# A change to a kernel

A Trainium2 kernel in Tile. Each change is traced through the code before it is run; then its result is given, and at the end why.

## The inputs

From the reference program:

~~~python
D_MODEL = 1024
BATCH = 1
SEQ = 128
DEPTH = 1
DEC_BATCH = 1
DEC_SEQ = 1024
PAST_LEN = 128
GRID_W = 64
NH_M = 4
DH_M = D_MODEL // NH_M
D_MLSTM = NH_M * DH_M
CHUNK = 64
N_Q = 8
N_KV = 2
G_Q = N_Q // N_KV
DH_A = 128
D_ATT_Q = N_Q * DH_A
D_ATT_KV = N_KV * DH_A
N_FREQ = DH_A // 4
ROPE_BASE = 10000.0
D_FF = 4 * D_MODEL
Q_BLOCK = 128
EPS = 1e-6
ALPHA = (2 * DEPTH) ** 0.25
BETA = (8 * DEPTH) ** -0.25
SPLITS = (D_MLSTM, D_MLSTM, D_MLSTM, D_MLSTM, 4 * NH_M, D_ATT_Q, D_ATT_KV, D_ATT_KV, D_MODEL, D_MODEL)
D_IN = sum(SPLITS)
kernel_name = 'hybrid_mlstm_gqa_dit_step'
_first_inputs = setup_inputs
_narrow_inputs = setup_inputs
~~~

The reference program's inputs, by name, type and shape:

~~~text
x_prompt: float32 [1, 128, 1024]
x_sample: float32 [1, 1024, 1024]
cache_k: float32 [1, 1, 128, 2, 128]
cache_v: float32 [1, 1, 128, 2, 128]
state_C: float32 [1, 1, 2, 4, 256, 256]
state_n: float32 [1, 1, 2, 4, 256]
state_m: float32 [1, 1, 2, 4]
c: float32 [1, 1024]
c_ctx: float32 [1024]
w_mod: float32 [1, 1024, 6144]
b_mod: float32 [1, 6144]
w_in: float32 [1, 1024, 7696]
b_gates: float32 [1, 16]
mlstm_norm_g: float32 [1, 1024]
q_norm_g: float32 [1, 128]
k_norm_g: float32 [1, 128]
w_bm: float32 [1, 1024, 1024]
w_ba: float32 [1, 1024, 1024]
w_out: float32 [1, 1024, 1024]
ln1_g: float32 [1, 1024]
ln1_b: float32 [1, 1024]
w_up: float32 [1, 1024, 4096]
w_down: float32 [1, 4096, 1024]
ln2_g: float32 [1, 1024]
ln2_b: float32 [1, 1024]
~~~

## The kernel

This version passes the check below. Parts that the changes do not touch are left out, as marked.

~~~python
from contextlib import ExitStack
import numpy as np
import concourse.bass as bass
import concourse.tile as tile
from concourse import mybir
from concourse._compat import with_exitstack
F32 = mybir.dt.float32
F32R = mybir.dt.float32r
AF = mybir.ActivationFunctionType
ALU = mybir.AluOpType
AX = mybir.AxisListType
D = 1024
KT = 8
NT = 9
NS = 8
TB = 384
NTB = 3
NFB = 16
SORD = (0, 1, 2, 6, 7, 8, 3, 4, 5)
NH = 4
DH = 256
DFF = 4096
EPS = 1e-6
ALPHA = 2.0 ** 0.25
NEG = -1e30
RESERVE = 26.0
PRIME = 8
QM, KM, VM, OM, GT, QA, KA, VA, GM, GA = 0, 1024, 2048, 3072, 4096, 4112, 5136, 5392, 5648, 6672
# ... lines 29 to 37 left out
):
    nc = tc.nc
    PSUM = bass.MemoryType.PSUM
    w_mod, w_in, w_bm, w_ba, w_out, w_up, w_down = (
        a[0] for a in (w_mod, w_in, w_bm, w_ba, w_out, w_up, w_down)
    )
    def pool(stack, name, bufs=1, **kw):
        return stack.enter_context(tc.tile_pool(name=name, bufs=bufs, reuse_waits="tile", **kw))
    def f(ap):
        return ap.bitcast(F32)
    cst = pool(ctx, "cst")
    tp = pool(ctx, "tp", 6)
    wp = pool(ctx, "wp", 4)
    rp = pool(ctx, "rp", 2)
    dr = pool(ctx, "dr", 1, space=bass.MemoryType.DRAM)
    def load(out, in_):
        nc.sync.dma_start(out=out, in_=in_)
    def store(out, in_):
        nc.sync.dma_start(out=out, in_=in_)
    def split(hi, lo, src):
        nc.scalar.activation(out=hi, in_=src, func=AF.Copy)
        nc.vector.tensor_tensor(out=lo, in0=src, in1=f(hi), op=ALU.subtract)
    def mm3(out, terms, start=True, stop=True):
        n = len(terms)
        for i, ((ah, al), (bh, bl)) in enumerate(terms):
            nc.tensor.matmul(out, lhsT=ah, rhs=bh, start=start and i == 0, stop=False)
            nc.tensor.matmul(out, lhsT=ah, rhs=bl, start=False, stop=False)
            nc.tensor.matmul(out, lhsT=al, rhs=bh, start=False, stop=stop and i == n - 1)
    def mm3g(out, terms, step, cost):
        n = len(terms)
        for i in range(0, n, step):
            mm3(out, terms[i:i + step], i == 0, i + step >= n)
            yield cost * step * 3
    def wslot(views, shape, wpool=None, tag="w"):
        raw = rp.tile([128, 1024], F32, tag="raw", name="raw")
        rv = raw[:].rearrange("p (k n) -> p k n", n=shape)
        for c0, ap in views:
            load(rv[:, :, c0:c0 + ap.shape[2]], ap)
        wpool = wpool or wp
        hi = wpool.tile([128, 1024], F32R, tag=tag + "h", name="wh")
        lo = wpool.tile([128, 1024], F32R, tag=tag + "l", name="wl")
        split(hi[:], lo[:], raw[:])
        return hi[:].rearrange("p (k n) -> p k n", n=shape), lo[:].rearrange("p (k n) -> p k n", n=shape)
    def kview(w):
        return w.rearrange("(k p) n -> p k n", p=128)
    def w_token(w, cols):
        v = kview(w)
        slots = []
        for q in range(4):
            views, c0 = [], 0
            for a, n in cols:
                views.append((c0, v[:, 2 * q:2 * q + 2, a:a + n]))
                c0 += n
            slots.append(wslot(views, 512))
        return [(slots[k // 2][0][:, k % 2, :], slots[k // 2][1][:, k % 2, :]) for k in range(KT)]
    def w_pair(w, a):
        v = kview(w)
        slots = [wslot([(0, v[:, 4 * q:4 * q + 4, a:a + 256])], 256) for q in range(2)]
        return [[(slots[k // 4][0][:, k % 4, 128 * m:128 * m + 128],
                  slots[k // 4][1][:, k % 4, 128 * m:128 * m + 128]) for k in range(KT)] for m in range(2)]
    def t_alloc():
        hi = tp.tile([128, KT, TB], F32R, tag="t", name="th")
        lo = tp.tile([128, KT, TB], F32R, tag="t", name="tl")
        return hi, lo
    def t_cols(t, k, s):
        o = (s % 3) * 128
        return t[0][:, k, o:o + 128], t[1][:, k, o:o + 128]
    ident = cst.tile([128, 128], F32, name="ident")
    sel = cst.tile([128, 2], F32, name="sel")
    mask = cst.tile([128, 2, 128], F32, name="mask")
    modT = cst.tile([128, 48, 2], F32, name="modT")
    sc1p = cst.tile([128, 8, 2], F32, name="sc1p")
    sc2p = cst.tile([128, 8, 2], F32, name="sc2p")
    bmT = cst.tile([128, 48], F32, name="bmT")
    silu = cst.tile([128, KT, 32], F32, name="silu")
    mgn = cst.tile([128, 24], F32, name="mgn")
    mg = mgn[:, 0:8]
    gq = cst.tile([128, 128], F32, name="gq")
    gk = cst.tile([128, 128], F32, name="gk")
    tmA = cst.tile([128, NT, 4, 4], F32, name="tmA")
    tmW = cst.tile([128, NT, 2, 4], F32, name="tmW")
    dec = cst.tile([128, 2, 4, NT], F32, name="dec")
    mhalf = cst.tile([128, 4], F32, name="mhalf")
    nc.gpsimd.memset(mhalf[:], -0.5)
    gmod = dr.tile([2, 2, 1024], F32, name="gmod")
    def mod_finish(n, ps, mmt, psx, tagx, brow, half=None):
# ... lines 124 to 127 left out
        if n // 2 in (2, 5):
            row = psx.tile([128, 512], F32, tag=tagx, name="modrow")
# ... lines 130 to 132 left out
        else:
            nb = w // 128
            b0 = a // 128
            mt = psx.tile([128, 4, 2], F32, tag=tagx, name="modt")
# ... lines 137 to 142 left out
    def xrow(s):
        return x_sample[0, 128 * s:128 * s + 128, :] if s < NS else x_prompt[0]
# ... lines 145 to 148 left out
    fmp = pool(stf, "fmp", 3, side="right")
# ... lines 150 to 152 left out
    def gtile(shape=(128, 512)):
        return psg.tile(list(shape), F32, tag="g", name="g")
    def ttile(shape):
        return ps1.tile(list(shape), F32, tag="t", bufs=1, name="pt")
    def modulate(dst, s, srct, scp, sh0, tt):
        g = 0 if s < NS else 1
        for b in range(2):
# ... lines 160 to 172 left out
    def ctile(shape):
        tag, bufs = (("kv", 2), ("t", 1), ("kv", 2))[rot[0] % 3]
        rot[0] += 1
        return ps1.tile(list(shape), F32, tag=tag, bufs=bufs, name="pc")
    kvd = [[dr.tile([128, 514], F32, name=f"kvd{h}_{s}") for s in range(NT)] for h in range(NH)]
    qd = [[dr.tile([128, 2, TB], F32, name=f"qd{h}_{b}") for b in range(NTB)] for h in range(NH)]
    hmd = [[dr.tile([128, 2, 128], F32, name=f"hmd{h}_{s}") for s in range(NT)] for h in range(NH)]
    ud = dr.tile([2, 2, 4, 1152], F32, name="ud")
    dd = dr.tile([2, 4, NT], F32, name="dd")
    qTd = [[dr.tile([128, 4, 128], F32, name=f"qTd{j}_{s}") for s in range(NT)] for j in range(2)]
    kTd = [dr.tile([128, 2, 128], F32, name=f"kTd{s}") for s in range(NT)]
    vd = [dr.tile([128, 256], F32, name=f"vd{s}") for s in range(NT)]
    gad = {nm: [[dr.tile([128, 2, TB], F32, name=f"{nm}{p}_{b}") for b in range(NTB)] for p in range(4)]
           for nm in ("om", "gm", "ga")}
    pad = [[dr.tile([128, 2, TB], F32, name=f"pa{p}_{b}") for b in range(NTB)] for p in range(4)]
    y0d = [dr.tile([128, D], F32, name=f"y0d{s}") for s in range(3)]
    x1d = [dr.tile([128, D], F32, name=f"x1d{s}") for s in range(NT)]
    bsd = [[dr.tile([128, 2, 258], F32, name=f"bs{h}_{s}") for s in range(NS)] for h in range(NH)]
    C512, C384 = 0.2135, 0.16
    def proj_kv(h):
        w = w_token(w_in, [(KM + 256 * h, 256), (VM + 256 * h, 256)])
        yield 0
        for s in range(NT):
            g = gtile()
            yield from mm3g(g[:], [(t_cols(hT[s // 3], k, s), w[k]) for k in range(KT)], 2, C512)
            kv = stgs[-1].tile([128, 514], F32, tag="kv", name="kvs")
            nc.vector.tensor_copy(out=kv[:, 0:512], in_=g[:])
            nc.gpsimd.memset(kv[:, 512:513], 1.0)
            nc.gpsimd.memset(kv[:, 513:514], 0.0)
            store(kvd[h][s][:], kv[:])
    def proj_pair(a, dst):
        w = w_pair(w_in, a)
        yield 0
        for b in range(NTB):
            for m in range(2):
                g = gtile()
                yield from mm3g(g[:, 0:TB], [(w[m][k], (hT[b][0][:, k, :], hT[b][1][:, k, :])) for k in range(KT)], 2, C384)
                st = fmp.tile([128, TB], F32, tag="fm", name="fm")
                nc.vector.tensor_copy(out=st[:], in_=g[:, 0:TB])
                store(dst[b][:, m, :], st[:])
    def mod_late(n, half):
        a = 512 * n + 256 * half
        ps = gtile((128, 256))
        for q in range(2):
            raw = rp.tile([128, 1024], F32, tag="raw", name="raw")
            rv = raw[:].rearrange("p (k n) -> p k n", n=256)
            load(rv, wm[:, 4 * q:4 * q + 4, a:a + 256])
            for k in range(4):
                nc.tensor.matmul(ps[32 * k:32 * k + 32, :], lhsT=silu[:, 4 * q + k, :], rhs=rv[:, k, :], start=q == 0, stop=q == 1)
            yield 0.5
        brow = None
        if n // 2 in (2, 5):
            brow = stgs[-1].tile([128, 514], F32, tag="kv", name="brow")[0:2, 0:256]
            load(brow, b_mod[0, a:a + 256].partition_broadcast(2))
        mmt = stgs[-1].tile([128, 514], F32, tag="kv", name="mmt")[:, 0:256]
        nc.vector.tensor_copy(out=mmt, in_=ps[:])
        yield 0
        yield 0
        mod_finish(n, None, mmt, ps1, "t", brow, half)
    def run(gen):
        for _ in gen:
            pass
    hT = [t_alloc() for _ in range(NTB)]
    gw = ctx.enter_context(ExitStack())
    gwp = pool(gw, "gwp", 1)
    wgr = gwp.tile([128, KT, 16], F32, name="wgr")
    wgh = gwp.tile([128, KT, 4, 32], F32R, name="wgh")
    wgl = gwp.tile([128, KT, 4, 32], F32R, name="wgl")
    IG = gwp.tile([36, 1152], F32, name="IG")
    FF = gwp.tile([36, 1152], F32, name="FF")
    bg = gwp.tile([128, 1], F32, name="bg")
    m0 = gwp.tile([36, 1], F32, name="m0")
# ... lines 245 to 248 left out
    def gate_mm(g, b, ks, start, stop):
        mm3(g[:, 0:TB], [((wgh[:, k, :, :].rearrange("p g r -> p (g r)"), wgl[:, k, :, :].rearrange("p g r -> p (g r)")),
                          (hT[b][0][:, k, :], hT[b][1][:, k, :])) for k in ks], start, stop)
    with ExitStack() as s0:
        p0 = pool(s0, "p0", 1)
        cT = p0.tile([128, 2, KT], F32, name="cT")
        load(cT[:, 0, :], c.rearrange("b (p k) -> p (b k)", k=KT))
        load(cT[:, 1, :], c_ctx.rearrange("(p k) -> p k", k=KT))
        sg = p0.tile([128, 2, KT], F32, name="sg")
# ... lines 258 to 260 left out
        bml = p0.tile([72, 128], F32, name="bml")
        def mod_load(n, q):
            ch = p0.tile([128, 4, 512], F32, tag="ch", bufs=4, name="ch")
            load(ch[:], wm[:, 4 * q:4 * q + 4, 512 * n:512 * n + 512])
            return ch
        def mod_mm(n, chs):
            ps = ps1.tile([128, 512], F32, tag="kv", bufs=2, name="pm")
            for q in range(2):
                for k in range(4):
                    nc.tensor.matmul(ps[32 * k:32 * k + 32, :], lhsT=silu[:, 4 * q + k, :], rhs=chs[q][:, k, :],
                                     start=q == 0, stop=q == 1)
            mmt = p0.tile([128, 4, 128], F32, tag="hf", bufs=2, name="mmt")[:].rearrange("p a b -> p (a b)")
            mod_finish(n, ps, mmt, ps1, "t", None)
# ... lines 274 to 281 left out
        for j, src in enumerate((0, 8, 4, 12)):
# ... lines 283 to 292 left out
        wz = p0.tile([128, D], F32, tag="xt", bufs=2, name="wz")[:].rearrange("p (k j r) -> p k j r", k=KT, j=4)
        nc.gpsimd.memset(wz, 0.0)
        for j, src in enumerate((0, 8, 4, 12)):
            nc.gpsimd.tensor_copy(out=wz[:, :, j, 0:4], in_=wgr[:, :, src:src + 4])
        split(wgh[:], wgl[:], wz)
        xT = p0.tile([128, 4, 1152], F32, name="xT")
        for s in range(NT):
            g = 0 if s < NS else 1
            o = (s % 3) * 128
            if s % 2:
                xt = p0.tile([128, D], F32, tag="xt", bufs=2, name="xt")
            else:
                xt = rp.tile([128, D], F32, tag="raw", name="xt")
# ... lines 306 to 310 left out
            hf = p0.tile([128, 4, 128], F32, tag="hf", bufs=2, name="hf")
# ... lines 312 to 325 left out
        go = ps1.tile([128, 2, 512], F32, tag="o", bufs=1, name="go")
        gs = ps1.tile([128, 512], F32, tag="s", bufs=1, name="gs")
# ... lines 328 to 334 left out
        for b in range(NTB):
            cuts = ((0, TB, 0),) if b < 2 else ((0, 256, 0), (256, TB, 1))
            for k in range(4, KT):
                hf = p0.tile([128, 4, 128], F32, tag="hf", bufs=2, name="hf")[:].rearrange("p a b -> p (a b)")
# ... lines 339 to 352 left out
    with ExitStack() as sg_:
        gp = pool(sg_, "gp", 1)
        T1 = gp.tile([36, 1152], F32, name="T1")
        BB = gp.tile([36, 1152], F32, name="BB")
        MM = gp.tile([36, 1152], F32, name="MM")
        MI = gp.tile([36, NT], F32, name="MI")
        K1 = gp.tile([128, 1152], F32, name="K1")
        K2 = gp.tile([64, 1152], F32, name="K2")
        UW = gp.tile([36, 2, 1152], F32, name="UW")
# ... lines 362 to 378 left out
        def cv(ap):
            return ap.rearrange("p (c t) -> p c t", t=128)
# ... lines 381 to 392 left out
        for d in range(2):
            store(o_m[0, 0, d].rearrange("(p o) -> p o", o=1), MM[32 * d:32 * d + 4, 1151:1152])
        def nat(dst, r, op):
            op(dst[r:r + 4, :], slice(0, 4), slice(0, 1152))
        def rows(src, dst, r0, op):
            op(dst[r0:r0 + 4], src[0:4, :])
            op(dst[r0 + 32:r0 + 36, 0:1024][:, ::-1], src[32:36, 0:1024])
            op(dst[r0 + 32:r0 + 36, 1024:1152][:, ::-1], src[32:36, 1024:1152])
        def ex(scale):
            return lambda o, i: nc.scalar.activation(out=o, in_=i, func=AF.Exp, scale=scale)
        nc.vector.tensor_tensor(out=cv(T1[:]), in0=cv(BB[:]), in1=MI[:].unsqueeze(2).to_broadcast([36, NT, 128]), op=ALU.add)
        rows(T1, UW[:, 1, :], 0, ex(1.0))
        decs = gp.tile([36, NT], F32, name="decs")
# ... lines 406 to 433 left out
    def mt(shape, tag, bufs=1, dt_=F32):
        return mp.tile(list(shape), dt_, tag=tag, bufs=bufs, name=tag)
    def load_kv(h, s):
        kv = mt([128, 514], "kvt", 2)
        load(kv[:], kvd[h][s][:])
        vh, vl = mt([128, 258], "vh", 2, F32R), mt([128, 258], "vl", 2, F32R)
        split(vh[:], vl[:], kv[:, 256:514])
        return kv, (vh, vl)
    def kv_update(kv, v, h, s, d):
        wk = mt([128, 256], "wk")
        nc.vector.tensor_scalar(wk[:], kv[:, 0:256], tmW[:, s, d, h:h + 1], None, ALU.mult)
        wh, wl = mt([128, 256], "wkh", 2, F32R), mt([128, 256], "wkl", 2, F32R)
        split(wh[:], wl[:], wk[:])
        out = []
        for m in range(2):
            ps = ps1.tile([128, 512], F32, tag="kv", bufs=2, name="kvp")
            sl = slice(128 * m, 128 * m + 128)
            mm3(ps[:, 0:258], [((wh[:, sl], wl[:, sl]), (v[0][:], v[1][:]))])
            out.append(ps)
        return out
    def load_state(dst, h, d):
        load(dst[:, :, 0:256], state_C[0, 0, d, h].rearrange("(k p) e -> p k e", p=128))
        nc.gpsimd.tensor_copy(out=dst[:, :, 256:257], in_=mgn[:, 8 + 8 * d + 2 * h:10 + 8 * d + 2 * h].unsqueeze(2))
        nc.gpsimd.memset(dst[:, :, 257:258], 0.0)
    def mlstm(h):
# ... lines 459 to 493 left out
        def finish_h(s, hs):
            pt = ttile([128, 2, 128])
            for m in range(2):
                nc.tensor.transpose(pt[:, m, :], hs[:, 128 * m:128 * m + 128], ident[:])
            ho = mt([128, 2, 128], "ho", 2)
            for m in range(2):
                nc.scalar.activation(out=ho[:, m, :], in_=pt[:, m, :], func=AF.Copy, scale=mg[:, 2 * h + m:2 * h + m + 1])
            store(hmd[h][s][:], ho[:])
# ... lines 502 to 504 left out
        for s in range(NT):
# ... lines 506 to 509 left out
            sp = ps1.tile([128, 512], F32, tag="s", bufs=1, name="sp")
# ... lines 511 to 516 left out
            if sample:
# ... lines 518 to 522 left out
                qh, ql = mt([128, 2, 2, 128], "qh", 1, F32R), mt([128, 2, 2, 128], "ql", 1, F32R)
                split(qh[:], ql[:], qw[:])
                sts = []
                for nm, src in (("f", fw), ("b", bw)):
                    th, tl = mt([128, 2, 258], "sth" + nm, 1, F32R), mt([128, 2, 258], "stl" + nm, 1, F32R)
                    split(th[:], tl[:], src[:])
                    sts.append((th, tl))
            yield 1
            if pend is not None:
                finish_h(*pend)
            if s + 1 < NT:
                nxt_in = first(s + 1)
                yield 1
            op = ps1.tile([128, 2, 512], F32, tag="o", bufs=1, name="op")
# ... lines 537 to 545 left out
            ha = mt([128, 256], "ha")
            nc.scalar.activation(out=ha[:], in_=op[:, 0, 0:256], func=AF.Copy, scale=r[:, 0:1])
            hs = mt([128, 256], "hs", 2)
            nc.vector.scalar_tensor_tensor(out=hs[:], in0=op[:, 1, 0:256], scalar=r[:, 1:2], in1=ha[:], op0=ALU.mult, op1=ALU.add)
# ... lines 550 to 556 left out
            if sample:
                if s < NS - 1:
                    ps = kv_update(kv, v, h, s, 0)
                    nxt = mt([128, 2, 258], "st", 3)
                    for m in range(2):
                        nc.vector.scalar_tensor_tensor(out=nxt[:, m, :], in0=fw[:, m, :], scalar=dec[:, 0, h, s:s + 1],
                                                       in1=ps[m][:, 0:258], op0=ALU.mult, op1=ALU.add)
                    fw = nxt
                    yield 1
            else:
                for d in range(2):
                    ps = kv_update(kv, v, h, s, d)
                    fin = mt([128, 2, 258], "st", 3)
                    for m in range(2):
                        nc.scalar.activation(out=fin[:, m, :], in_=ps[m][:, 0:258], func=AF.Copy)
                    store(o_C[0, 0, d, h].rearrange("(k p) e -> p k e", p=128), fin[:, :, 0:256])
                    nc.gpsimd.tensor_copy(out=mgn[:, 8 + 8 * d + 2 * h:10 + 8 * d + 2 * h], in_=fin[:, :, 256])
                    yield 1
            pend = (s, hs)
        if h == NH - 1:
            pt = ttile([16, 128])
            nc.tensor.transpose(pt[:], mgn[:, 8:24], ident[:])
            no = mt([16, 128], "no")
            nc.vector.tensor_copy(out=no[:], in_=pt[:])
            store(o_n[0, 0].rearrange("d h (k p) -> (d h k) p", p=128), no[:])
        finish_h(*pend)
        yield 1
    def qk_prep(ps, nh, gain, s, dst, cache_out=None):
        n = nh * 128
        xq = mt([128, 4, 128], "xq", 4)
        nc.scalar.activation(out=xq[:, 0:nh, :], in_=ps[:, 0:n], func=AF.Copy)
        xq = xq[:, 0:nh, :]
        ss = mt([128, 4], "qss", 2)
# ... lines 590 to 595 left out
        nc.vector.tensor_tensor(out=xq, in0=xq, in1=gain[:].unsqueeze(1).to_broadcast([128, nh, 128]), op=ALU.mult)
        if cache_out is not None:
            store(cache_out, xq)
        if s < NS:
            cs = mt([128, 2, 128], "cs", 2)
# ... lines 601 to 611 left out
        def fin():
            pt = ttile([128, 4, 128])
            for i in range(nh):
                nc.tensor.transpose(pt[:, i, :], xq[:, i, :], ident[:])
            qs = mt([128, 4, 128], "qs")
            nc.scalar.activation(out=qs[:, 0:nh, :], in_=pt[:, 0:nh, :], func=AF.Copy)
            store(dst, qs[:, 0:nh, :])
        return fin
    def tok_prep(cols, each):
        w = w_token(w_in, [(cols, 512)])
        yield 0
        fin = []
        for s in range(NT):
            g = gtile()
            gen = mm3g(g[:], [(t_cols(hT[s // 3], k, s), w[k]) for k in range(KT)], 2, C512)
            for i, t in enumerate(gen):
                yield t
                if i == 3 and len(fin) == 2:
                    fin.pop(0)()
            fin.append(each(g, s))
        late.extend(fin)
    def proj_q(j):
        yield from tok_prep(QA + 512 * j, lambda g, s: qk_prep(g, 4, gq, s, qTd[j][s][:]))
    def kva(g, s):
        va = mt([128, 256], "va", 1)
        nc.scalar.activation(out=va[:], in_=g[:, 256:512], func=AF.Copy)
        store(vd[s][:], va[:])
        if s == NS:
            store(o_cv[0, 0].rearrange("t h d -> t (h d)"), va[:])
        return qk_prep(g, 2, gk, s, kTd[s][:], o_ck[0, 0] if s == NS else None)
    FT, FP = 9 * 24 * C512, 6 * 24 * C384
    done = set()
    late = []
    def filler():
        mods = [mod_late(n, half) for n in range(4, 12) for half in range(2)]
        jobs = []
        for h in range(1, NH):
            jobs += [(proj_kv(h), 36), (proj_pair(QM + 256 * h, qd[h]), 24)]
            jobs += [(tok_prep(KA, kva), 36), (proj_q(0), 36), (proj_q(1), 36)][h - 1:h]
        for nm, a in (("om", OM), ("gm", GM), ("ga", GA)):
            jobs += [(proj_pair(a + 256 * p, gad[nm][p]), 24) for p in range(4)]
        for i, (j, n) in enumerate(jobs):
            if i == 0:
                next(j)
            md = None
            nx = jobs[i + 1][0] if i + 1 < len(jobs) else None
            for c, t in enumerate(j):
                if c == n - PRIME and nx is not None:
                    next(nx)
                if c in (5, 11) and late:
                    late.pop(0)()
                yield t
                if c == 8 and mods:
                    md = mods.pop(0)
                if c >= 8 and c % 2 and md is not None:
                    x = next(md, None)
                    if x is None:
                        md = None
                    else:
                        yield x
            while late and nx is None:
                late.pop(0)()
            done.add(i)
        for m in mods:
            yield from m
        nc.vector.tensor_scalar(sc2p[:], modT[:, 32:40, :], 1.0, None, ALU.add)
    fill = filler()
    left = [6 * FT + 15 * FP - RESERVE]
    def pull(t):
        while t > 0:
            x = next(fill, None)
            if x is None:
                return
            t -= x
            left[0] -= x
    units = NH * (7 + 1 + 9 * 4)
    for h in range(NH):
        while h and 3 * h - 2 not in done:
            pull(0.1)
        for _ in mlstm(h):
            pull(left[0] / max(units, 1))
            units -= 1
    st1.close()
    st2 = ctx.enter_context(ExitStack())
    ps2 = pool(st2, "ps2", 1, space=PSUM)
    ap_ = pool(st2, "ap", 1)
    haT = []
    def at(shape, tag, bufs=1, dt_=F32):
        return ap_.tile(list(shape), dt_, tag=tag, bufs=bufs, name=tag)
    def t2(shape):
        return psg.tile(list(shape), F32, tag="g", name="t2")
    KH = at([128, 2, 1152], "kh", 1, F32R)
    KL = at([128, 2, 1152], "kl", 1, F32R)
    VH = at([128, NT, 256], "vh", 1, F32R)
    VL = at([128, NT, 256], "vl", 1, F32R)
    def prologue():
        for g in range(2):
# ... lines 709 to 713 left out
            for j in range(2):
                sl = slice(512 * g, 512 * g + 512)
                split(KH[:, j, sl].rearrange("p (s t) -> p s t", t=128), KL[:, j, sl].rearrange("p (s t) -> p s t", t=128),
                      kv[:, :, j, :])
        ck = at([128, 1152], "pe", 2)
# ... lines 719 to 721 left out
        for j in range(2):
            nc.tensor.transpose(pt[:, j, :], ck[:, 128 * j:128 * j + 128], ident[:])
        split(KH[:, :, 1024:1152], KL[:, :, 1024:1152], pt[:])
        for g in range(3):
            vf = at([128, 1152], "pe", 2)
# ... lines 727 to 730 left out
            yield 3
            split(VH[:, 3 * g:3 * g + 3, :], VL[:, 3 * g:3 * g + 3, :], vv)
        pf = at([128, 1152], "pe", 2)
        load(pf[:, 0:256], kTd[NS][:].rearrange("p j t -> p (j t)"))
        load(pf[:, 256:512], vd[NS][:])
        yield 3
        pkv.extend([wp.tile([128, 1024], F32R, tag="wh", name="pkh"), wp.tile([128, 1024], F32R, tag="wl", name="pkl")])
        split(pkv[0][:, 0:512], pkv[1][:, 0:512], pf[:, 0:512])
    pkv = []
    def gsplit(hi, lo, src):
        nc.gpsimd.tensor_copy(out=hi, in_=src)
        nc.gpsimd.tensor_tensor(out=lo, in0=src, in1=f(hi), op=ALU.subtract)
    def haT_out(hq, c0, pv):
        done_, n = 0, pv.shape[1]
        while done_ < n:
            b, o = divmod(c0 + done_, TB)
            w = min(n - done_, TB - o)
            split(haT[b][0][:, hq, o:o + w], haT[b][1][:, hq, o:o + w], pv[:, done_:done_ + w])
            done_ += w
    def load_q(hq, s0, n):
        q = at([128, 2, 128], "qf", 2)
        for i in range(n):
            load(q[:, i, :], qTd[hq // 4][s0 + i][:, hq % 4, :])
        return q
    qblk, pblk, pexp = {}, {}, {}
    units = [(b, hq, i) for b in range(4) for hq in range(8) for i in range(2)]
    def att_s(u):
# ... lines 758 to 764 left out
        sa = ps2.tile([128, 2, 512], F32, tag="sa", bufs=2, name="sa")
        sb = ps2.tile([128, 512], F32, tag="sb", bufs=1, name="sb")
        for ch in (2, 0, 1):
            sl = slice(ch * TB, ch * TB + TB)
            out = sb[:, 0:TB] if ch == 2 else sa[:, ch, 0:TB]
            mm3(out, [((qh[:], ql[:]), (KH[:, j, sl], KL[:, j, sl]))])
        nm = at([128, 2], "nm", 3)
        rs = at([128, 2], "rs", 3)
        pe = at([128, 1152], "pe", 2)
        nc.vector.tensor_reduce(nm[:, 1:2], sb[:, 0:TB], AX.X, ALU.max, negate=True)
        nc.vector.tensor_reduce(nm[:, 0:1], sa[:, :, 0:TB], AX.XY, ALU.max, negate=True)
        nc.vector.tensor_tensor(out=nm[:, 0:1], in0=nm[:, 0:1], in1=nm[:, 1:2], op=ALU.min)
        nc.scalar.activation(out=pe[:, 768:1152], in_=sb[:, 0:TB], func=AF.Exp, bias=nm[:, 0:1], accum_out=rs[:, 1:2])
        nc.scalar.activation(out=pe[:, 0:768].rearrange("p (c n) -> p c n", n=TB), in_=sa[:, :, 0:TB], func=AF.Exp,
                             bias=nm[:, 0:1], accum_out=rs[:, 0:1])
        nc.vector.tensor_tensor(out=rs[:, 0:1], in0=rs[:, 0:1], in1=rs[:, 1:2], op=ALU.add)
        nc.vector.reciprocal(out=rs[:, 0:1], in_=rs[:, 0:1])
        nc.gpsimd.tensor_scalar(pe[:], pe[:], rs[:, 0:1], 1.0, ALU.mult, ALU.mult)
        pexp[u] = pe
    def att_t(u, g):
        b, hq, i = units[u]
        if i == 0:
            pblk[u // 2, g] = (at([128, 3, 256], "ph", 6, F32R), at([128, 3, 256], "pl", 6, F32R))
        hi, lo = pblk[u // 2, g]
        pt = t2([128, 3, 128])
        for k in range(3):
            kt = 3 * g + k
            nc.tensor.transpose(pt[:, k, :], pexp[u][:, kt * 128:kt * 128 + 128], ident[:])
        split(hi[:, :, i * 128:i * 128 + 128], lo[:, :, i * 128:i * 128 + 128], pt[:])
    def att_v(n):
        b, hq, _ = units[2 * n]
        j = hq // 4
        pv = ps2.tile([128, 512], F32, tag="v", bufs=1, name="pv")
        for kt in range(NT):
            hi, lo = pblk[n, kt // 3]
            sl = slice(128 * j, 128 * j + 128)
            mm3(pv[:, 0:256], [((VH[:, kt, sl], VL[:, kt, sl]), (hi[:, kt % 3, :], lo[:, kt % 3, :]))], kt == 0, kt == NT - 1)
            yield
        haT_out(hq, 256 * b, pv[:, 0:256])
        yield
    def att_prompt(j):
        raw = rp.tile([128, 1024], F32, tag="raw", name="pq")
        qf, pe = raw[:, 0:512], raw[:, 512:1024]
        load(qf, qTd[j][NS][:].rearrange("p h t -> p (h t)"))
        qh = wp.tile([128, 1024], F32R, tag="wh", name="pqh")[:, 0:512]
        ql = wp.tile([128, 1024], F32R, tag="wl", name="pql")[:, 0:512]
        gsplit(qh, ql, qf)
        yield
        sp = t2([128, 4, 128])
        for i in range(4):
            sl = slice(128 * i, 128 * i + 128)
            mm3(sp[:, i, :], [((qh[:, sl], ql[:, sl]), (pkv[0][:, 128 * j:128 * j + 128], pkv[1][:, 128 * j:128 * j + 128]))])
        nm = at([128, 4], "pnm", 2)
        rs = at([128, 4], "prs", 2)
        nc.vector.tensor_reduce(nm[:], sp[:], AX.X, ALU.max, negate=True)
        for i in range(4):
            nc.scalar.activation(out=pe[:, 128 * i:128 * i + 128], in_=sp[:, i, :], func=AF.Exp, bias=nm[:, i:i + 1],
# ... lines 822 to 829 left out
        hi, lo = pkv[0][:, 512:1024], pkv[1][:, 512:1024]
# ... lines 831 to 837 left out
    def prompt_all():
        for j in range(2):
            yield from att_prompt(j)
    def step(gen, n):
        for _ in range(n):
            if gen is not None:
                next(gen, None)
# ... lines 845 to 851 left out
    haT.extend(t_alloc() for _ in range(NTB))
    pr = prompt_all()
    NU = len(units)
# ... lines 855 to 881 left out
    def dt_(shape, tag, bufs=1, ty=F32):
        return dp.tile(list(shape), ty, tag=tag, bufs=bufs, name=tag)
    def g3t(shape=(128, 512)):
        return ps3.tile(list(shape), F32, tag="g", name="g3")
    def t3(shape):
        return ps3t.tile(list(shape), F32, tag="t", name="t3")
    def resident(w, feature, qs=range(8)):
        v = kview(w)
        out = []
        for q in qs:
            wpl = wp if q < 4 else xw
            if feature:
                p, half = q // 2, q % 2
                out.append(wslot([(0, v[:, 4 * half:4 * half + 4, 256 * p:256 * p + 256])], 256, wpl))
            else:
                half, kq = q // 4, q % 4
                out.append(wslot([(0, v[:, 2 * kq:2 * kq + 2, 512 * half:512 * half + 512])], 512, wpl))
        return out
    def feat(ws, m, k):
        hi, lo = ws[2 * (m // 2) + k // 4]
        c0 = 128 * (m % 2)
        return hi[:, k % 4, c0:c0 + 128], lo[:, k % 4, c0:c0 + 128]
    def make_hmo(b, t, hs=range(NH)):
        for h in hs:
            om = dt_([128, 2, TB], "m", 8)
            hm = dt_([128, 2, TB], "m", 8)
            load(om[:], gad["om"][h][b][:])
            for i in range(3):
                load(hm[:, :, 128 * i:128 * i + 128], hmd[h][3 * b + i][:])
            nc.scalar.activation(out=om[:], in_=om[:], func=AF.Sigmoid)
            nc.vector.tensor_tensor(out=om[:], in0=om[:], in1=hm[:], op=ALU.mult)
            split(t[0][:, 2 * h:2 * h + 2, :], t[1][:, 2 * h:2 * h + 2, :], om[:])
    def x_alloc():
        return (t2x.tile([128, KT, TB], F32R, tag="x", name="xh"), t2x.tile([128, KT, TB], F32R, tag="x", name="xl"))
# ... lines 916 to 932 left out
    for b in range(NTB):
        mg_ = mrg[b]
        for p in range(4):
# ... lines 936 to 946 left out
            if b + 1 < NTB:
                make_hmo(b + 1, hmo[b + 1], (p,))
    def ln_stats(st, mk):
        mv = mk([128, 2], "bmv", 2)
        nc.vector.bn_aggr(out=mv[:], in_=st[:].rearrange("p a b -> p (a b)"))
        rs = mk([128, 1], "brs", 2)
        nc.gpsimd.tensor_scalar(rs[:], mv[:, 1:2], EPS, None, ALU.add)
        nc.gpsimd.tensor_tensor(out=rs[:], in0=rs[:], in1=mhalf[:, 0:1], op=ALU.pow)
        return mv, rs
    def layer_norm(y, mk, gain, bias):
        st = mk([128, 2, 6], "bst", 2)
        for i in range(2):
            nc.vector.bn_stats(out=st[:, i, :], in_=y[:, 512 * i:512 * i + 512])
        mv, rs = ln_stats(st, mk)
        nc.vector.scalar_tensor_tensor(out=y, in0=y, scalar=mv[:, 0:1], in1=gain, op0=ALU.subtract, op1=ALU.mult)
        nc.vector.scalar_tensor_tensor(out=y, in0=y, scalar=rs[:], in1=bias, op0=ALU.mult, op1=ALU.add)
    x1s = {}
    def modulate2(s, tt=None):
        if s // 3 not in h2T:
            h2T[s // 3] = t_alloc()
        hf = dt_([128, KT, 128], "m", 8)
        modulate(hf, s, x1s[s], sc2p, 24, tt or t3)
        o = (s % 3) * 128
        split(h2T[s // 3][0][:, :, o:o + 128], h2T[s // 3][1][:, :, o:o + 128], hf[:])
# ... lines 971 to 1025 left out
    def residual(mk, acc_s, s, g2):
        nc.vector.tensor_tensor(out=acc_s, in0=acc_s, in1=g2, op=ALU.mult)
        for half in range(2):
            cs = slice(512 * half, 512 * half + 512)
            x1 = mk([128, 512], "x1", 2)
            load(x1[:], x1d[s][:, cs])
            nc.vector.scalar_tensor_tensor(out=acc_s[:, cs], in0=x1[:], scalar=ALPHA, in1=acc_s[:, cs], op0=ALU.mult, op1=ALU.add)
    def finish(mk, acc_s, s, l2, nmu, rs, centred, n):
        out = y_sample[0, 128 * s:128 * s + 128, :] if s < NS else y_prompt[0]
        w = D // n
        for i in range(n):
            cs = slice(w * i, w * i + w)
            y = acc_s[:, cs]
            if not centred:
                nc.scalar.activation(out=y, in_=y, func=AF.Identity, bias=nmu[:])
            nc.vector.scalar_tensor_tensor(out=y, in0=y, scalar=rs[:], in1=l2[0][:, cs], op0=ALU.mult, op1=ALU.mult)
            nc.vector.tensor_tensor(out=y, in0=y, in1=l2[1][:, cs], op=ALU.add)
            store(out[:, cs], y)
    def stats_dve(mk, st):
        mv, rs = ln_stats(st, mk)
        nmu = mk([128, 1], "nmu", 2)
        nc.vector.tensor_scalar(nmu[:], mv[:, 0:1], -1.0, None, ALU.mult)
        return nmu, rs, False
    def stats_act(mk, y, jk):
        sm, nmu, ss, rs = (mk([128, 1], nm, n) for nm, n in (("sm", 1), ("nmu", 2), ("sq", 1), ("brs", 2)))
        nc.scalar.activation(out=jk, in_=y, func=AF.Copy, accum_out=sm[:])
        nc.gpsimd.tensor_scalar(nmu[:], sm[:], -1.0 / D, None, ALU.mult)
        nc.scalar.activation(out=y, in_=y, func=AF.Identity, bias=nmu[:])
        nc.scalar.activation(out=jk, in_=y, func=AF.Square, accum_out=ss[:])
        nc.gpsimd.tensor_scalar(rs[:], ss[:], 1.0 / D, EPS, ALU.mult, ALU.add)
        nc.gpsimd.tensor_tensor(out=rs[:], in0=rs[:], in1=mhalf[:, 0:1], op=ALU.pow)
        return nmu, rs, True
    def down_w(fbs):
        return [wslot([(0, wdv[:, 2 * fb + m:2 * fb + m + 1, :])], 1024) for fb in fbs for m in range(2)]
    def down(mk, acc, toks, fbs, parts, ws, g2, l2, late):
# ... lines 1061 to 1064 left out
        for n, (i, s) in enumerate(toks):
# ... lines 1066 to 1070 left out
            for half in range(2):
                cs = slice(512 * half, 512 * half + 512)
                g = psd.tile([128, 512], F32, tag="d", bufs=4, name="d4")
# ... lines 1074 to 1092 left out
    def load_l2(l2):
        load(l2[0], ln2_g[0].partition_broadcast(128))
        load(l2[1], ln2_b[0].partition_broadcast(128))
    s4a = ctx.enter_context(ExitStack())
    fa = pool(s4a, "fa", 1)
    def fat(shape, tag, bufs=1, ty=F32):
        return (fs if tag in "rx" else fa).tile(list(shape), ty, tag=tag, bufs=bufs, name=tag)
    def up_plain(fb, each):
# ... lines 1101 to 1103 left out
        for m in range(2):
            g = ps4.tile([128, 512], F32, tag="u", name="u4")
# ... lines 1106 to 1113 left out
    def last_mod():
        if late_:
            modulate2(late_.pop())
# ... lines 1117 to 1120 left out
    dacc = [[psa.tile([128, 512], F32, tag=f"a{i}{h}", name=f"pa{i}{h}") for h in range(2)] for i in range(3)]
    T0 = (0, 1, 2)
    def down_bank(fb, a, ws, each):
        for i in range(3):
            ts_ = slice(128 * i, 128 * i + 128)
            for half in range(2):
                cs = slice(512 * half, 512 * half + 512)
                mm3(dacc[i][half][:], [((a[0][:, m, ts_], a[1][:, m, ts_]), (w[0][:, 0, cs], w[1][:, 0, cs]))
                                       for m, w in enumerate(ws)], fb == 0, fb == NFB - 1)
            if each:
                each(i)
    nxt = up_plain(1, lambda: None)
    modulate2(SORD[-1], lambda shape: ps4.tile(list(shape), F32, tag="u", name="u4"))
# ... lines 1134 to 1136 left out
    for nm in ("s2", "s3", "a22"):
        acts[nm] = tuple(tf.tile([128, 4, TB], F32R, tag=nm + e, name="tf" + nm + e) for e in "hl")
    s4t = ctx.enter_context(ExitStack())
    tt4 = pool(s4t, "tt4", 1, side="right")
    forms = act_forms(lambda shape, tag: tt4.tile(list(shape), F32, tag=tag, name=tag))
    def some_forms():
        next(forms, None)
    for fb in range(NFB - 2):
        down_bank(fb, a, down_w([fb]), None)
        a, nxt = nxt, up_plain(fb + 2, some_forms)
    for _ in forms:
# ... lines 1148 to 1151 left out
    def fft(shape, tag, bufs=1, ty=F32):
        return (fs if tag in "rx" else ff).tile(list(shape), ty, tag=tag, bufs=bufs, name=tag)
# ... lines 1154 to 1156 left out
    ORDER = ("a11", "a22", "a12", "s2", "s1", "s3", "s4")
    BANK = "xyxpzpz"
    uf = tp.tile([128, 6, 512], F32R, tag="t", name="uf")
    ab = tp.tile([128, 4, 768], F32R, tag="t", name="ab")
    cnt = [0]
    def up_forms(fb):
        raw = []
        for kh in range(2):
            t = rp.tile([128, 1024], F32, tag="raw", name="raw") if fb else fft([128, 1024], "raw", 2)
# ... lines 1166 to 1168 left out
        a11, a21 = raw[0][:, :, 0:128], raw[0][:, :, 128:256]
        a12, a22 = raw[1][:, :, 0:128], raw[1][:, :, 128:256]
        tmp = [wp.tile([128, 1024], F32R, tag="w" + e, name="wt" + e)[:] for e in "hl"]
        tmp = [f(t[:, 512 * i:512 * i + 512]).rearrange("p (k n) -> p k n", n=128) for t in tmp for i in range(2)]
        def comb(i, x, y, op):
            nc.gpsimd.tensor_tensor(out=tmp[i], in0=x, in1=y, op=op)
            return tmp[i]
        def form(src):
            j = cnt[0] % 3
            cnt[0] += 1
            hi, lo = (uf[:, j + 3 * e, :].rearrange("p (k n) -> p k n", n=128) for e in range(2))
            split(hi, lo, src)
            return hi, lo
        s1 = comb(0, a21, a22, ALU.add)
        s2 = comb(1, s1, a11, ALU.subtract)
# ... lines 1184 to 1188 left out
        s3 = comb(2, a11, a21, ALU.subtract)
        yield form(s3)
        s4 = comb(3, a12, s2, ALU.subtract)
        yield form(s4)
    def up_begin(fb):
        gen = up_forms(fb)
        return gen, [next(gen) for _ in range(3)]
    y0 = [fft([128, D], "y0", 3) for _ in T0]
    def out0_bank(s):
        for half in range(2):
            cs = slice(512 * half, 512 * half + 512)
            nc.vector.tensor_tensor(out=y0[s][:, cs], in0=dacc[s][half][:], in1=g2a[:, cs], op=ALU.mult)
        store(y0d[s][:], y0[s][:])
    def out0(s):
        y = ft([128, D], "g2")
        load(y[:], y0d[s][:])
        st = ft([128, 2, 6], "bst", 2)
        def halves(src, fn):
            for half in range(2):
                cs = slice(512 * half, 512 * half + 512)
                t = ft([128, 512], "x1", 2)
                load(t[:], src[:, cs] if src is x1d[s] else src[0, cs].partition_broadcast(128))
                fn(y[:, cs], t[:], half)
        def first(yc, t, half):
            nc.vector.scalar_tensor_tensor(out=yc, in0=t, scalar=ALPHA, in1=yc, op0=ALU.mult, op1=ALU.add)
            nc.vector.bn_stats(out=st[:, half, :], in_=yc)
# ... lines 1215 to 1227 left out
    aa = [fp.tile([128, 2, 768], F32R, tag="aa" + e, name="aa" + e) for e in "hl"]
    aa = ((aa[0][:], aa[1][:]), (ab[:, 0:2, :], ab[:, 2:4, :]))
    def ft(shape, tag, bufs=1, ty=F32):
        return (fs if tag in ("r", "x", "u1", "u2") else ar).tile(list(shape), ty, tag=tag, bufs=bufs, name=tag)
    def half_out(a, m, b, src):
        r = ft([128, TB], "r", 2)[:]
        nc.scalar.activation(out=r, in_=src, func=AF.Relu)
        nc.scalar.activation(out=r, in_=r, func=AF.Square)
        sl = slice(b * TB, b * TB + TB)
        split(a[0][:, m, sl], a[1][:, m, sl], r)
    def up_halves(pre, a, each):
        gen, w = pre
        bank, u = {}, {}
        def tmp(nm):
            u[nm] = ft([128, 512], "x", 2)[:, 0:TB] if nm in "vw" else ft([128, TB], nm)[:]
            return u[nm]
        def tsum(out, x, y):
            nc.vector.tensor_tensor(out=out, in0=x, in1=y, op=ALU.add)
        for j, nm in enumerate(ORDER):
            fresh = BANK[j] not in bank
            if fresh:
                bank[BANK[j]] = (psd.tile([128, 512], F32, tag=BANK[j], name="p" + BANK[j]) if BANK[j] in "pz" else
                                 ps4.tile([128, 512], F32, tag="u", name="u4"))
# ... lines 1251 to 1277 left out
    LATE = (8, 3)
# ... lines 1279 to 1282 left out
    acc = ar.tile([128, 6, D], F32, name="acc")
    for fb in range(NFB - 2):
        nxt = up_halves(pre, aa[(fb + 1) % 2], lambda: None)
# ... lines 1286 to 1294 left out
    def some1():
        if todo:
            i, s = todo.pop(0)
            residual(ft, acc[:, i, :], s, g2s[:])
    nxt = up_halves(pre, aa[1], some1)
    l2 = tp.tile([128, 3, D], F32, tag="t", name="l2")
# ... lines 1301 to 1304 left out
_INS = ['x_prompt', 'x_sample', 'cache_k', 'cache_v', 'state_C', 'state_n', 'state_m', 'c', 'c_ctx',
        'w_mod', 'b_mod', 'w_in', 'b_gates', 'mlstm_norm_g', 'q_norm_g', 'k_norm_g', 'w_bm', 'w_ba', 'w_out',
        'ln1_g', 'ln1_b', 'w_up', 'w_down', 'ln2_g', 'ln2_b']
_OUTS = [((1, 128, 1024), 'float32'), ((1, 1024, 1024), 'float32'), ((1, 1, 128, 2, 128), 'float32'),
# ... lines 1309 to 1328 left out
def kernel(**inputs):
# ... lines 1330 to 1335 left out
    for name, a in [(k, inputs[k]) for k in _INS] + _constants():
        a = np.ascontiguousarray(a)
        arrays[f"in_{name}_dram"] = a
        args.append(nc.dram_tensor(f"in_{name}_dram", a.shape, _mybir.dt.from_np(a.dtype), kind="ExternalInput").ap())
    for i, (shape, dtype) in enumerate(_OUTS):
        dt = _mybir.dt.from_np(np.dtype(dtype))
        args.append(nc.dram_tensor(f"out_{i}_dram", shape, dt, kind="ExternalOutput").ap())
# ... lines 1343 to 1347 left out
~~~

## The check

Each version is built for the chip and then run in the instruction-level simulator with its race detector on. The run must end, and the outputs must be finite and agree with the reference within bounds. A version can fail by a data race, a semaphore race, a deadlock, NaN or inf, wrong values, a read of memory that it has not written, or a refusal by the build. The simulator fills memory that was never written with NaN and refuses most reads of bytes that still belong to an earlier tile. Tile gives a tile its slot at its first write; tiles of one tag take their slots in the order in which the code first writes them, while other ready work may be reordered; a deadlock over slots is found when the kernel is built.

## Change 1, to the kernel above

~~~diff
--- before.py
+++ after.py
@@ -642,14 +642,15 @@
     FT, FP = 9 * 24 * C512, 6 * 24 * C384
     done = set()
     late = []
+    gpairs = [(a + 256 * p, gad[nm][p]) for nm, a in (("om", OM), ("gm", GM), ("ga", GA)) for p in range(4)]
+    NPL, RES = 5, 12.0
     def filler():
         mods = [mod_late(n, half) for n in range(4, 12) for half in range(2)]
         jobs = []
         for h in range(1, NH):
             jobs += [(proj_kv(h), 36), (proj_pair(QM + 256 * h, qd[h]), 24)]
             jobs += [(tok_prep(KA, kva), 36), (proj_q(0), 36), (proj_q(1), 36)][h - 1:h]
-        for nm, a in (("om", OM), ("gm", GM), ("ga", GA)):
-            jobs += [(proj_pair(a + 256 * p, gad[nm][p]), 24) for p in range(4)]
+        jobs += [(proj_pair(a, dst), 24) for a, dst in gpairs[:NPL]]
         for i, (j, n) in enumerate(jobs):
             if i == 0:
                 next(j)
@@ -661,7 +662,7 @@
                 if c in (5, 11) and late:
                     late.pop(0)()
                 yield t
-                if c == 8 and mods:
+                if (c == 8 or c == 20 and n == 36) and mods and md is None:
                     md = mods.pop(0)
                 if c >= 8 and c % 2 and md is not None:
                     x = next(md, None)
@@ -676,7 +677,7 @@
             yield from m
         nc.vector.tensor_scalar(sc2p[:], modT[:, 32:40, :], 1.0, None, ALU.add)
     fill = filler()
-    left = [6 * FT + 15 * FP - RESERVE]
+    left = [6 * FT + (3 + NPL) * FP - RES]
     def pull(t):
         while t > 0:
             x = next(fill, None)
@@ -692,6 +693,151 @@
             pull(left[0] / max(units, 1))
             units -= 1
     st1.close()
+    sts_ = ctx.enter_context(ExitStack())
+    psS = pool(sts_, "psS", 2, space=PSUM)
+    sp_ = pool(sts_, "sp", 1)
+    tS = {nm: tuple(sp_.tile([128, 4, TB], F32R, name="tS" + nm + e) for e in "hl") for nm in ("s1", "s2", "s3", "a22")}
+    tS["a11"] = tuple(t[:, 0:4, :] for t in hT[1])
+    tS["a12"] = tuple(t[:, 4:8, :] for t in hT[1])
+    tS["s4"] = tuple(t[:, 4:8, :] for t in hT[2])
+    ufS = sp_.tile([128, 6, 512], F32R, name="ufS")
+    cntS = [0]
+    def sft(nm, w=TB):
+        return sp_.tile([128, w], F32, tag=nm, name="S" + nm)
+    def t_formsS():
+        src = {"a11": tS["a11"], "b12": tuple(t[:, 0:4, :] for t in hT[2]), "a12": tS["a12"], "s4": tS["s4"]}
+        for k in range(4):
+            full = []
+            for nm, t in src.items():
+                d = sft("f" + nm)
+                nc.vector.tensor_tensor(out=d[:], in0=f(t[0][:, k, :]), in1=f(t[1][:, k, :]), op=ALU.add)
+                full.append(d)
+                yield
+            b11, b12, b21, b22 = full
+            t3 = sft("ft3")
+            for dst, x, y, nm in ((t3, b22, b12, "s3"), (b11, b12, b11, "s1"), (b22, b22, b11, "s2"), (b21, b21, b22, "a22")):
+                nc.vector.tensor_tensor(out=dst[:], in0=x[:], in1=y[:], op=ALU.subtract)
+                split(tS[nm][0][:, k, :], tS[nm][1][:, k, :], dst[:])
+                yield
+    wiv = kview(w_in)
+    def prepS(a):
+        raws, slots = [], []
+        for q in range(2):
+            raw = rp.tile([128, 1024], F32, tag="raw", name="raw")
+            rv = raw[:].rearrange("p (k n) -> p k n", n=256)
+            load(rv, wiv[:, 4 * q:4 * q + 4, a:a + 256])
+            hi = wp.tile([128, 1024], F32R, tag="wh", name="wh")
+            lo = wp.tile([128, 1024], F32R, tag="wl", name="wl")
+            split(hi[:], lo[:], raw[:])
+            raws.append(rv)
+            slots.append(tuple(t[:].rearrange("p (k n) -> p k n", n=256) for t in (hi, lo)))
+        return raws, slots
+    def combS(raws):
+        a11, a21 = raws[0][:, :, 0:128], raws[0][:, :, 128:256]
+        a12, a22 = raws[1][:, :, 0:128], raws[1][:, :, 128:256]
+        c = {}
+        for nm, x, y, op in (("s1", a21, a22, ALU.add), ("s2", "s1", a11, ALU.subtract), ("s3", a11, a21, ALU.subtract),
+                             ("s4", a12, "s2", ALU.subtract)):
+            t = sft("c" + nm, 512)[:].rearrange("p (k n) -> p k n", n=128)
+            nc.gpsimd.tensor_tensor(out=t, in0=c[x] if isinstance(x, str) else x, in1=c[y] if isinstance(y, str) else y, op=op)
+            c[nm] = t
+        return c
+    def plainS(slots, dst):
+        for m in range(2):
+            g = gtile()
+            w = [tuple(t[:, k % 4, 128 * m:128 * m + 128] for t in slots[k // 4]) for k in range(KT)]
+            yield from mm3g(g[:, 0:TB], [(w[k], (hT[0][0][:, k, :], hT[0][1][:, k, :])) for k in range(KT)], 2, C384)
+            st = fmp.tile([128, TB], F32, tag="fm", name="fm")
+            nc.scalar.activation(out=st[:], in_=g[:, 0:TB], func=AF.Copy)
+            store(dst[0][:, m, :], st[:])
+    def formS(src):
+        j = cntS[0] % 3
+        cntS[0] += 1
+        hi, lo = (ufS[:, j + 3 * e, :].rearrange("p (k n) -> p k n", n=128) for e in range(2))
+        split(hi, lo, src)
+        return hi, lo
+    def begin_forms(c):
+        return {nm: formS(c[nm]) for nm in ("s2", "s1", "s3")}
+    def halvesS(slots, c, w, dst, each):
+        w["a11"] = tuple(t[:, :, 0:128] for t in slots[0])
+        w["a12"] = tuple(t[:, :, 0:128] for t in slots[1])
+        w["a22"] = tuple(t[:, :, 128:256] for t in slots[1])
+        bank, u = {}, {}
+        def out(m, b):
+            st = fmp.tile([128, TB], F32, tag="fm", name="fm")
+            u["out"] = (st, dst[1 + b][:, m, :])
+            return st[:]
+        def done_out():
+            store(u["out"][1], u["out"][0][:])
+        def tsum(o, x, y):
+            nc.vector.tensor_tensor(out=o, in0=x, in1=y, op=ALU.add)
+            return o
+        for j, nm in enumerate(("a11", "a22", "a12", "s2", "s1", "s3", "s4")):
+            b = "xyxpzpz"[j]
+            fresh = b not in bank
+            if fresh:
+                bank[b] = psS.tile([128, 512], F32, tag=b if b in "pz" else "u", bufs=1 if b in "pz" else 2, name="S" + b)
+            o = bank[b][:, 0:TB]
+            (wh, wl), (bh, bl) = w[nm], tS[nm]
+            for k in range(4):
+                for i, (x, y) in enumerate(((wh, bh), (wh, bl), (wl, bh))):
+                    nc.tensor.matmul(o, lhsT=x[:, k, :], rhs=y[:, k, :], start=fresh and k == 0 and i == 0,
+                                     stop=k == 3 and i == 2, skip_group_check=True)
+            if j in (0, 1, 4):
+                t = u[j] = sft("uwwwv"[j])[:]
+                nc.scalar.activation(out=t, in_=o, func=AF.Copy)
+            elif j == 2:
+                nc.scalar.activation(out=out(0, 0), in_=o, func=AF.Copy)
+                done_out()
+            elif j == 3:
+                u[3] = tsum(sft("u2")[:], u[0], o)
+                w["s4"] = formS(c["s4"])
+            elif j == 5:
+                tsum(u[0], u[0], o)
+                tsum(out(1, 1), u[0], u[4])
+                done_out()
+                tsum(out(1, 0), u[0], u[1])
+                done_out()
+            else:
+                tsum(out(0, 1), u[3], o)
+                done_out()
+            each(j)
+    spairs = gpairs[NPL:11]
+    n = len(spairs)
+    preps = [prepS(spairs[0][0])]
+    comb = combS(preps[0][0])
+    fw_ = begin_forms(comb)
+    build = t_formsS()
+    def building(gen):
+        for _ in gen:
+            next(build, None)
+            next(build, None)
+    building(fill)
+    preps.append(prepS(spairs[1][0]))
+    for i in range(2):
+        building(plainS(preps[i][1], spairs[i][1]))
+    run(build)
+    for i in range(n):
+        nxt = {}
+        def each(j):
+            if j == 3:
+                if i + 1 < n:
+                    nxt["c"] = combS(preps[i + 1][0])
+            elif j == 5 and i + 2 < n:
+                preps.append(prepS(spairs[i + 2][0]))
+            elif j == 5 and i + 2 == n:
+                nxt["fill"] = proj_pair(*gpairs[11])
+            elif j == 6 and i + 1 < n:
+                nxt["w"] = begin_forms(nxt["c"])
+        halvesS(preps[i][1], comb, fw_, spairs[i][1], each)
+        if "fill" in nxt:
+            fill = nxt["fill"]
+            next(fill)
+        if i + 1 < n:
+            comb, fw_ = nxt["c"], nxt["w"]
+            if i:
+                run(plainS(preps[i + 1][1], spairs[i + 1][1]))
+    sts_.close()
     st2 = ctx.enter_context(ExitStack())
     ps2 = pool(st2, "ps2", 1, space=PSUM)
     ap_ = pool(st2, "ap", 1)
~~~

### Trace

1. The hunks, in order.
   - Hunk 1: adds `gpairs` (12 entries), `NPL, RES = 5, 12.0`, and queues only `gpairs[:5]` as filler jobs.
   - Hunk 2: a mod is also popped at `c == 20` of 36-step jobs, guarded by `md is None`. It touches psg "g", rp "raw", the "kv" tag and ps1 "t".
   - Hunk 3: `left` now starts from `6 * FT + (3 + NPL) * FP - RES`.
   - Hunk 4: after `st1.close()` come pools `psS` (PSUM tags u, p, z) and `sp_`, the tiles `tS` and `ufS`, scratch tags, the wh/wl/raw tags, and writes of `gad`. `fill` is then rebound.

2. Are all 12 pairs covered? `gpairs[:5]` is om0 to om3 and gm0. `spairs = gpairs[5:11]` is gm1 to gm3 and ga0 to ga2, so n = 6. `gpairs[11]` is ga3, built by `proj_pair` at i = 4. For the six, `plainS` writes `dst[0]` and `halvesS` writes `dst[1 + b]`. plainS runs for 0 and 1 in the first loop, then for i+1 = 2..5 at i = 1..4. Each pair gets it exactly once.

3. Do the mods finish before ps1 closes? A mod takes five `next` calls: c = 9, 11, 13, 15, 17, the last returning None. The second pop at 20 runs at 21 to 29. The six 36-step jobs give 12 and the three early pairs give 3, so the sixteenth is popped in om0, job 9 of 14. Total filler work is 6·46.1 + 8·23.04 + 16 ≈ 477. The start value of `left` is ≈ 449, so about 28 units remain at `st1.close()`: a short tail of om3, plus gm0. The margin over om0 is about three pairs. The two `late` closures of proj_q(1) pop at c = 5 and 11 of om0. `mlstm` is partly left out, so its yield count rests on `units`.

4. Can the second mod tie up "g" or "kv"? The shift from 8 to 20 is a multiple of the four steps per token tile. The mod's PSUM tile again lies between two gtiles, and in the `proj_kv` jobs one kvs tile falls between mmt and finish, after c = 27 instead of c = 15. Every older tile's last use waits on nothing younger of the same tag.

5. Weight slots: wp has 4 each of wh and wl. `prepS(spairs[0][0])` is written before the rest of the filler. At about c = 19 of om3, gm0 has already been primed (c = 16). The tag order is om3 ×2, gm0 ×2, prep0 ×2. Prep0 waits for om3's last matmuls, which depend on hT, om3's weights and psg, not on prep0. If gm0 came after prep0 instead, it would wait on om3 just the same. Prep1 takes gm0's slots. At i = 0, j = 5, prep2 takes prep0's, whose readers are plainS(0) and the a11, a22, a12 products at j = 0..2. At i = 4, `next(fill)` takes prep4's after its j = 2. No cycle forms.

6. Raw slots: rp has 2. Prep1's raws live until `combS(preps[i + 1][0])` at j = 3; prep2's loads are written at j = 5. The steps between (plainS, build) load no raw. At i = 4, prep5's raws are read at j = 3 and ga3's loads follow after the call. This closes.

7. Scratch with one slot per tag: at j = 3 `w["s4"] = formS(c["s4"])` comes before `each(j)`, so old cs4 is read before new cs4 is written. Old cs1 to cs3 were read by `begin_forms`. Tags u, w, v have their last reads at j = 5 and u2 at j = 6, before the next call's j = 0.

8. Rotation in `ufS`: the first begin_forms gives s2→0, s1→1, s3→2. Then s4→0, after the s2 matmuls. At j = 6 cnt = 4, giving s2→1, s1→2, s3→0. Slot 0 held s4, whose matmuls are written just before `each(6)`. The next s4 goes to 7 % 3 = 1, after s2. Each overwrite follows its readers in traced order, so Tile's dependencies cover it.

9. Algebra. With A indexed (m, k-half), the names match the raw slices: a21 is raws[0] columns 128..255. S1 = A21+A22, S2 = S1−A11, S3 = A11−A21, S4 = A12−S2. On the B side, b11 and b21 come from hT[1], b12 and b22 from hT[2]; `full` unpacks as b11, b12, b21, b22. The in-place chain gives T3 = B22−B12, T1 = B12−B11, T2 = B22−T1, and "a22" = B21−T2 = −T4. Each right-hand side is read before it is overwritten.
   - Bank x: P1, then P1+P2 → out(0,0) = C11.
   - u[3] = P1+P6. Bank p at j = 5 holds P6+P7, so u[0] = P1+P6+P7.
   - out(1,1) = that + P5. out(1,0) = that + A22·(−T4) = C21.
   - Bank z at j = 6 holds P5+P3, so out(0,1) = P1+P6+P5+P3 = C12.

   All four blocks are right. The sums hi+lo restore the source nearly in full, and all products stay three-term.

10. PSUM flags: `start` is true only at a fresh tile's first matmul. The second product goes to the same columns with start false. The Trainium skill's PSUM page says such a matmul adds where the bit is set and that engine reads leave the bits alone. x, y, p and z are separate banks, so no group clears another. The banks are u 2 + p 1 + z 1 = 4, while the later `ps2` needs 2·2 + 1 + 1 = 6 beside psg, so there is room.

11. SBUF: tS new tiles 8·6144 = 49152; ufS 12288; f-tags 5·1536 = 7680; c-tags 4·2048 = 8192; u, w, u2, v 6144. The sum is 83456 B. The pool `ap_`, opened at the same stack level with fmp still in use by the filler, holds KH/KL 18432, VH/VL 18432, pe 9216, ph/pl 36864 and qf 2048, which is 84992 B before its hidden tiles. sp_ is smaller and is closed first, so it fits.

12. Legality: `combS` on GpSimd reads only SBUF, so the skill's ban on GpSimd in PSUM is respected. `tsum` has one PSUM input at most. The F32R operands are written by `split` as F32R. Shapes agree: lhsT [128,128], rhs [128,384].

13. Are all `tS` columns written before the products? `t_formsS` has 4·8 = 32 yields, and `run(build)` completes it before the first halvesS. hT[1] and hT[2] have been full since the earlier phase.

14. Rebound names: `n`, `i`, `nxt`, `each` are set at outer level and rebound or shadowed later where printed. `pull` reads `fill` at call time, so it sees ga3's generator. The consuming lines (845 to 851) are left out. They formerly drained roughly 42 units, and now 23 are left, with `next(fill)` having taken the priming yield.

15. Forecast: no fault was met. The riskiest new access is prepS's early claim on wh/wl while om3 and gm0 still hold all four slots; it is closed by om3's matmuls needing nothing from prep0. The residual doubt lies in the unseen drain of `fill`. The version is expected to pass.

Verdict before the run: it passes the check (chance of passing: 87 in 100).

### Result

The version passed the check. It also gave the right result on a Trainium2 chip.

## Why change 1 passed

A near version read memory that it had not written, or went out of bounds:

~~~text
RuntimeError: Attempt to read data for sbuf tensor modT_72 (id: 9) accessed memory that's partially uninitialized
~~~

From that version to this one:

~~~diff
--- before.py
+++ after.py
@@ -663,5 +663,5 @@
                     late.pop(0)()
                 yield t
-                if c in (8, 20) and mods and md is None:
+                if (c == 8 or c == 20 and n == 36) and mods and md is None:
                     md = mods.pop(0)
                 if c >= 8 and c % 2 and md is not None:
~~~

The easiest thing to break is a `mod_late` generator that is dropped halfway. It needs five `next` calls, and `md = None` at the start of each job discards whatever is unfinished. A pop at `c == 20` is advanced at 21, 23, 25, 27 and 29. A 36-step job reaches them all, but a 24-step pair stops at 23, after two calls. The condition `c == 20 and n == 36` keeps late pops out of the pairs. The early pop finishes at 17, before 20, and `md is None` keeps a running mod from being replaced.

The near version's `c in (8, 20)` also popped in pairs. By count, its first three pairs drop mods 3, 9 and 15, counted from 0. Mods 3 and 15 are `n` 5 and 11, gate halves. Mod 9 is `n` 8, `half` 1: `a` = 4352, so likely columns 34 and 35 of `modT`. Its matmuls ran, but `mmt` and `mod_finish` never did. The message names `modT` as partially uninitialized. The reader is likely the `sc2p` line over `modT[:, 32:40, :]`, since the message names no instruction. The rule comes from the code (a discarded generator emits nothing more) and from the checker's refusal of unwritten bytes.

The trace in hindsight. The forecast was right. Step 3 decided it: it counted five `next` calls, put the second pop at 21 to 29, and gave the early pairs one mod each. It never says that a pop at 20 in a 24-step pair would be cut after two calls, nor names `modT`, so the guard's purpose is only implied. The recounts agree: about 477 units against 449, 83456 B and 84992 B, 32 yields, slots 7 % 3 = 1. Step 3 leans on left-out parts of `mlstm`, step 11 on hidden `ap_` tiles, and step 14 on the unseen drain. The pass settles the drain of `fill`, the weight-slot order and the space.

To carry over. When a change starts a generator later inside a job that discards it at the job's end, count its remaining `next` calls against the shortest job that can start it, and find which tile its last part writes.
